# A change to a kernel

A Trainium2 kernel in raw Bass. Each change is traced through the code before it is run; then its result is given, and at the end why.

## The inputs

From the reference program:

~~~python
D_MODEL = 1024
BATCH = 1
SEQ = 256
DEPTH = 1
CHUNK = 64
CONV_DIM = D_MODEL
CONV_WIDTH = 31
GLA_HEADS = 4
GLA_DK = D_MODEL // 2
GLA_DV = D_MODEL
GLA_HK = GLA_DK // GLA_HEADS
GLA_HV = GLA_DV // GLA_HEADS
GATE_RANK = 16
GATE_TAU = 16.0
N_GROUPS = 8
EXPERTS_PER_GROUP = 8
N_EXPERTS = N_GROUPS * EXPERTS_PER_GROUP
TOP_K = 2
D_EXPERT = D_MODEL // 2
MOE_BLOCK = 128
LN_EPS = 1e-5
RMS_EPS = 1e-6
DEEPNORM_ALPHA = (2.0 * DEPTH) ** 0.25
DEEPNORM_BETA = (8.0 * DEPTH) ** -0.25
IN_SPLITS = (CONV_DIM, CONV_DIM, GLA_DK, GLA_DK, GLA_DV, GLA_DV, GATE_RANK, D_MODEL, D_MODEL)
D_IN_PROJ = sum(IN_SPLITS)
N_BRANCH = 4
BRANCH_W = D_MODEL // N_BRANCH
NEG_BIG = -1e30
LOG_FLOOR = 1e-30
HG_HEADS = 4
HG_DK = 128
HG_DV = BRANCH_W // HG_HEADS
POOL_WINDOWS = (2, 4, 8, 16)
POOL_GROUP = BRANCH_W // len(POOL_WINDOWS)
SA_HEADS = 4
SA_DH = BRANCH_W // SA_HEADS
IDX_HEADS = 8
IDX_DH = 64
TOPK_MAX = 256
Q_BLOCK = 128
N_MEM = 256
MEM_HEADS = 4
N_IN = sum(SPLIT_SIZES)
def setup_inputs(seed=0):
    out = dict(first_inputs(seed))
    for name, value in second_inputs(seed + 1).items():
        if name != "x":
            out[name + "_2"] = value
    return out
def setup_inputs(seed=0):
    import zlib
    import numpy as np
    out = dict(_drawn_inputs(seed))
    spreads = {}
    factors = {'b_in': 2.784,
     'conv_b': 3.034,
     'conv_ln_b': 4.501,
     'b_conv_out': 3.788,
     'b_gate_up': 2.757,
     'gla_norm_g': 2.8,
     'b_router_group': 5.668,
     'b_router_expert': 5.751,
     'norm_mem_2': 4.41}
    for name, (base, spread) in spreads.items():
        noise = np.random.default_rng([zlib.crc32(name.encode()), seed]).standard_normal(out[name].shape)
        drawn = base * np.exp(spread * noise) if base else spread * noise
        out[name] = __import__('jax').numpy.asarray(drawn.astype(out[name].dtype))
    for name, factor in factors.items():
        out[name] = (out[name] * factor).astype(out[name].dtype)
    return out
~~~

## The kernel

This version passes the check below. Parts that the changes do not touch are left out, as marked.

~~~python
from contextlib import ExitStack
import numpy as np
import concourse.bass as bass
from concourse import mybir
F32 = mybir.dt.float32
F32R = mybir.dt.float32r
I32 = mybir.dt.int32
ALU = mybir.AluOpType
ACT = mybir.ActivationFunctionType
AX = mybir.AxisListType.X
P = 128
T = 256
TT = T // P
D = 1024
DT = D // P
CHUNK = 64
NC = T // CHUNK
# ... lines 18 to 21 left out
NG, EPG, NE = 8, 8, 64
DE = 512
ET = DE // P
SLOTS = 32
# ... lines 26 to 28 left out
HH, HDV = 4, 64
# ... lines 30 to 32 left out
FT = FF // P
NSEL = 64
SLOT_COLS = 4096
RING = 6
RING2 = 4
# ... lines 38 to 57 left out
def columns(sizes):
    at, out = 0, {}
    for name, n in sizes.items():
        out[name] = (at, n)
        at += n
    return out, at
# ... lines 64 to 100 left out
class Banks:
    def __init__(self, sem, name):
        self.full = [sem(f"{name}_full{b}") for b in range(8)]
        self.free = [sem(f"{name}_free{b}") for b in range(8)]
        self.uses, self.place, self.turn = [0] * 8, {}, 0
    def take(self, pe, group):
        b = self.turn % 8
        self.turn += 1
        if self.uses[b]:
            pe.wait_ge(self.free[b], self.uses[b])
        self.uses[b] += 1
        self.place[group] = (b, self.uses[b])
        return b
    def wait_full(self, eng, group):
        b, n = self.place[group]
        eng.wait_ge(self.full[b], n)
        return b
    def wait_read(self, eng, group):
        b, n = self.place[group]
        eng.wait_ge(self.free[b], n)
    def free_of(self, group):
        return self.free[self.place[group][0]]
class Ring:
    def __init__(self, sem, name, slabs, slots, first=0):
        self.slots, self.first = slots, first
        self.landed = [sem(f"{name}_landed{s}") for s in range(slots)]
        self.slabs, self.last_group = slabs, {}
        self.index = {s: i for i, s in enumerate(slabs)}
        self.count = {}
        for i, s in enumerate(slabs):
            before = self.count[slabs[i - slots]] if i >= slots else 0
            self.count[s] = before + 16 * (2 if s.startswith("br") else 0 if s == "a0" else 1)
    def wait_landed(self, pe, slab):
        pe.wait_ge(self.landed[self.slot(slab)], self.count[slab])
        return self.slot(slab)
    def slot(self, slab):
        return (self.first + self.index[slab]) % self.slots
    def load(self, sp, banks, slab, dst, src):
        self.wait_free(sp, banks, slab)
        sp.dma_start(dst, src).then_inc(self.landed[self.slot(slab)], 16)
    def wait_free(self, sp, banks, slab):
        i = self.index[slab]
        if i >= self.slots:
            banks.wait_full(sp, self.last_group[self.slabs[i - self.slots]])
class Line:
    def __init__(self, eng):
        self.eng, self.count = eng, {}
    def done(self, ins, sem):
        ins.then_inc(sem, 1)
        self.count[sem.name] = self.count.get(sem.name, 0) + 1
        self.eng.wait_ge(sem, self.count[sem.name])
    def read(self, ins, banks, group):
        ins.then_inc(banks.free_of(group), 1)
        banks.wait_read(self.eng, group)
SLABS1 = ["a0", "g0", "a1", "g1", "k", "v0", "v1", "q", "r0", "r1", "ga0", "ga1", "gb0", "gb1",
          "go0", "go1", "co0", "co1", "wo0", "wo1"]
SLABS2 = (["mem", "z0", "z1", "z2", "z3", "z4", "z5", "gate1_0", "gate1_1", "gate3_0", "gate3_1", "br13",
           "gate0_0", "gate0_1", "gate2_0", "br02", "gate2_1", "o0", "o1"]
          + [f"ff{i}" for i in range(11)] + [f"dn{i}" for i in range(6)])
# ... lines 160 to 165 stand in the diff
        self.names, self.lines = {}, {}
        sb = lambda name, cols, dt=F32: ctx.enter_context(nc.sbuf_tensor(name, [P, cols], dt))
# ... lines 168 to 174 stand in the diff
        self.wf = sb("wf", DT * RANK)
        self.small = sb("small", GH * NC + GH)
        self.rowbuf = sb("rowbuf", DT * T)
        self.stats = sb("stats", NSTAT)
        self.rounds_int = sb("rounds_int", 1, I32)
        self.psum = ctx.enter_context(nc.psum_tensor("psum", [P, 8, 512], F32))
        self.banks1 = self.banks2 = Banks(self.sem, "bank")
        self.ring1 = Ring(self.sem, "ring1", SLABS1, RING2, first=RING1_FIRST)
        self.ring2 = Ring(self.sem, "ring2", SLABS2, RING2, first=RING2_FIRST)
    def sem(self, name):
        if name not in self.names:
            self.names[name] = self.ctx.enter_context(self.nc.semaphore(name))
        return self.names[name]
    def line(self, name, eng):
        return self.lines.setdefault(name, Line(eng))
    def A(self, slot, cols=2048, at=0):
        if slot >= 4:
            a = (slot - 4) * 2048 + at
            return self.shared[:, a:a + cols]
        return self.arena[:, slot * 2048 + at:slot * 2048 + at + cols]
    def parts(self, slot, cols=2048, at=0):
        a = (slot - 4) * 2048 + at
        return self.parts_of[:, a:a + cols]
# ... lines 198 to 202 left out
    def tiles(self, slot, n, w=T, at=0):
        return self.A(slot, n * w, at).rearrange("p (k t) -> p k t", k=n)
# ... lines 205 to 213 left out
    def row(self, name, at=0, n=None):
# ... lines 215 to 219 left out
    def gain(self, name):
# ... lines 221 to 223 left out
        buf, at = place[name]
# ... lines 225 to 241 left out
    def slab(self, slot, k=DT):
        return self.ring_cols(slot * SLOT_COLS, SLOT_COLS).rearrange("p (k n) -> p k n", k=k)
def pe_group(K, pe, banks, group, weights, acts, out=(slice(0, P), slice(0, T)), bias=None):
# ... lines 245 to 251 left out
    m.then_inc(banks.full[b], 1)
def keep_clocked(K, pe, banks, group, n):
# ... lines 254 to 256 left out
    m.then_inc(banks.full[b], 1)
    pe.drain().then_inc(banks.free[b], 1)
def pe_slab_tiles(K, pe, banks, ring, slab, groups, acts, first=0, last=True):
    w = K.slab(ring.wait_landed(pe, slab))
    for m, group in enumerate(groups):
        c = (first + m) * P
        pe_group(K, pe, banks, group, [w[:, k, c:c + P] for k in range(DT)], [acts[:, k, :] for k in range(DT)])
    if last:
        ring.last_group[slab] = groups[-1]
def pe_mean_by_tile(K, pe, banks, group, x, sem):
# ... lines 267 to 270 left out
    m.then_inc(banks.full[b], 1)
def turn_rows(K, pe, banks, name, rows, t):
    for half in range(2):
# ... lines 274 to 277 left out
        m.then_inc(banks.full[b], 1)
# ... lines 279 to 289 left out
def dve_centre(K, line, banks, group, x, sem):
    b = banks.wait_full(line.eng, group)
    for m in range(DT):
        ins = line.eng.tensor_tensor(x[:, m, :], x[:, m, :], K.psum[:, b, 0:T], ALU.subtract)
        if m < DT - 1:
            line.done(ins, K.sem(sem))
        else:
            line.read(ins, banks, group)
            line.eng.sem_inc(K.sem(sem), 1)
def three_passes(pe, out, w, x, start, stop):
    pe.matmul(out, w[0], x[0], start=start, stop=False)
    pe.matmul(out, w[0], x[1], start=False, stop=False)
    return pe.matmul(out, w[1], x[0], start=False, stop=stop)
# ... lines 303 to 313 left out
class InSplit:
    SLABS = ["g0", "a1", "g1", "k", "v0", "v1", "q", "r0", "r1", "ga0", "ga1"]
    ROWS = ("k", "v0", "v1")
    BUFS = 3
    def __init__(self, K):
        self.K = K
        self.x = [K.parts(s).rearrange("p (k t) -> p k t", k=DT) for s in (11, 15)]
        self.units = 4 * len(self.SLABS)
    def unit(self, slab):
        return 4 * self.SLABS.index(slab)
    def part(self, n, low):
        k = 2 if self.SLABS[n // 4] in self.ROWS else DT
        return self.K.parts(12 + n % self.BUFS, 1024, 1024 * low).rearrange("p (k n) -> p k n", k=k)
    def source(self, eng, n):
        slab, i = self.SLABS[n // 4], n % 4
        w = self.K.slab(self.K.ring1.wait_landed(eng, slab))
        return w[:, 2 * i:2 * i + 2, :] if slab in self.ROWS else w[:, :, i * P:(i + 1) * P]
    def wait_read(self, eng, n):
        slab, i = self.SLABS[n // 4], n % 4
        if slab not in self.ROWS:
            name = slab[:-1] if slab[-1] in "01" else slab
            self.K.banks1.wait_full(eng, f"{name}{i + (4 if slab[-1] == '1' else 0)}")
        elif i == 3:
            self.K.banks1.wait_full(eng, f"{slab}_{TT - 1}")
        else:
            eng.wait_ge(self.K.sem("rows_read"), 3 * self.ROWS.index(slab) + i + 1)
    def high(self, L, n):
        src = self.source(L.eng, n)
        if n >= self.BUFS:
            self.wait_read(L.eng, n - self.BUFS)
        L.done(L.eng.activation(self.part(n, 0), src, ACT.Copy), self.K.sem("in_high"))
    def low(self, L, n):
        src = self.source(L.eng, n)
        L.eng.wait_ge(self.K.sem("in_high"), n + 1)
        L.done(L.eng.tensor_tensor(self.part(n, 1), src, self.part(n, 0).bitcast(F32), ALU.subtract),
# ... lines 349 to 354 stand in the diff
    tiles = lambda name, a, n: [f"{name}{m}" for m in range(a, a + n)]
    q = K.tiles(5, GH)
# ... lines 357 to 362 left out
    for m in range(4):
        pe.wait_ge(S(f"first_in{m}"), 16)
        b = B.take(pe, f"a{m}")
        for j in range(DT):
            if m == 0 and j % 4 == 0:
                pe.wait_ge(S(f"x_in{j // 4}"), 16)
            ins = pe.matmul(K.psum[:, b, 0:T], w[:, m, j, :], x[:, j, :], start=(j == 0), stop=(j == DT - 1))
        ins.then_inc(B.full[b], 1)
    R.last_group["a0"] = "a3"
    split = InSplit(K)
    def slab_tiles(slab, name, a, some=range(4)):
        for m in some:
# ... lines 375 to 377 left out
            for j in range(DT):
                ins = three_passes(pe, K.psum[:, b, 0:T], [split.part(n, i)[:, j, :] for i in range(2)],
                                   [p[:, j, :] for p in split.x], j == 0, j == DT - 1)
            ins.then_inc(B.full[b], 1)
    pe.wait_ge(S("x_low"), DT)
    for slab, name, a in (("g0", "g", 0), ("a1", "a", 4), ("g1", "g", 4)):
# ... lines 384 to 388 left out
    def rows(slab, name, bias):
# ... lines 390 to 393 left out
        for i in range(4):
# ... lines 395 to 397 left out
            for t in range(TT):
                for j in range(2):
                    xt = [p[:, 2 * i + j, t * P:(t + 1) * P] for p in split.x]
                    ins = three_passes(pe, K.psum[:, banks[t], :], xt, [p[:, j, :] for p in w], False, i == 3 and j == 1)
                if i == 3:
                    ins.then_inc(B.full[banks[t]], 1)
            if i < 3:
                ins.then_inc(S("rows_read"), 1)
# ... lines 406 to 421 left out
    m.then_inc(B.full[b], 1)
    slab_tiles("q", "q", 0)
    pe.wait_ge(S("keys_decayed"), 1)
    for c in range(NC):
        t, r = c // 2, slice(CHUNK * (c % 2), CHUNK * (c % 2) + CHUNK)
        for pair in range(2):
# ... lines 428 to 431 left out
            m.then_inc(B.full[b], 1)
# ... lines 433 to 443 left out
        m.then_inc(B.full[b], 1)
    slab_tiles("ga0", "ga", 0, range(2))
    pe.wait_ge(S("o_squares"), 1)
    sq = K.tiles(10, DT)
    b = B.take(pe, "o_ms")
    for t in range(TT):
        for h in range(GH):
            c = t * GH + h
            for i in range(2):
                m = pe.matmul(K.psum[:, b, c:c + 1], sq[:, 2 * h + i, t * P:(t + 1) * P], K.c("j256")[:, 0:1],
                              start=(i == 0), stop=(i == 1))
    m.then_inc(B.full[b], 1)
    slab_tiles("ga0", "ga", 0, range(2, 4))
    pe.wait_ge(S("o_rstd"), 1)
    for pair in range(2):
        b = B.take(pe, f"o_rstd{pair}")
        for h in (2 * pair, 2 * pair + 1):
            for t in range(TT):
                c = 256 * (h % 2) + t * P
                m = pe.matmul(K.psum[:, b, c:c + P], K.stat("o_rstd", t * GH + h).to_broadcast([P, P]), K.c("ident"),
# ... lines 464 to 477 stand in the diff
    pe.wait_ge(S("conv_squares"), 1)
    pe_group(K, pe, B, "conv_var", [K.c("j1024")] * DT, [squares[:, j, :] for j in range(DT)])
    pe_slab_tiles(K, pe, B, R, "go1", tiles("go", 6, 2), y, first=2)
    pe.wait_ge(S("mem_squares"), 1)
# ... lines 482 to 507 stand in the diff
        if t:
            keep_clocked(K, pe, B, "clocked0", 5)
        pe.wait_ge(S("x1"), t + 1)
        turn_rows(K, pe, B, "turn_x", K.tiles(1, TT, D), t)
        b = B.take(pe, f"logits{t}")
        o = K.psum[:, b, 0:NG + NE]
# ... lines 514 to 517 left out
        pe.matmul(o, K.con[32:33, CON["ones"][0]:CON["ones"][0] + P], K.row("b_rt"), start=False, stop=True)\
          .then_inc(B.full[b], 1)
def block1_act(K, act):
    B, S, L = K.banks1, K.sem, K.line("act", act)
    ps = K.psum
# ... lines 523 to 525 left out
        L.read(act.activation(out, ps[rows, b, cols], func, bias=bias, scale=scale), B, group)
# ... lines 527 to 540 left out
        L.done(act.activation(flat, flat, ACT.Exp, scale=-1.0), S("soft_steps"))
        L.done(act.activation(flat, flat, ACT.Ln, bias=1.0), S("soft"))
    def outputs(slab, i):
        if slab in ("g0", "g1"):
# ... lines 545 to 560 left out
        elif slab in ("v0", "v1"):
# ... lines 562 to 567 left out
        elif slab in ("r0", "r1"):
            m = i + 4 * int(slab[1])
            evac(f"r{m}", K.tiles(7, DT)[:, m, :], ACT.Silu, bias=K.v("b_r", m))
        elif slab in ("ga0", "ga1"):
# ... lines 572 to 578 left out
    for n in range(split.units + split.BUFS):
        if n < split.units:
            split.high(L, n)
        done = n - split.BUFS
        if done < 0:
            continue
        slab, i = InSplit.SLABS[done // 4], done % 4
# ... lines 586 to 588 left out
        elif slab in ("r0", "r1") and i % 2:
            c = 2 * int(slab[1]) + i // 2
            evac(f"o{c}", o[:, :, c * CHUNK:(c + 1) * CHUNK], ACT.Copy, cols=slice(0, 512))
            if c == NC - 1:
                L.done(act.activation(K.A(10), K.A(4), ACT.Square), S("o_squares"))
        elif slab == "ga0" and i == 1:
            b = B.wait_full(act, "o_ms")
            L.read(act.activation(K.stat("o_rstd", 0, TT * GH), ps[:, b, 0:TT * GH], ACT.Sqrt, bias=K.c("rms_eps")),
# ... lines 597 to 606 stand in the diff
    act.wait_ge(S("conv_normed"), 1)
# ... lines 608 to 614 stand in the diff
        L.done(act.activation(K.stat("sd", t), K.stat("mean_var", 2 * t + 1), ACT.Sqrt, bias=K.c("ln_eps")), S("row_sd"))
        for half in range(2 - t):
            g = f"turn_x{t}_{half}"
            B.wait_full(act, g)
            L.read(act.activation(x1[:, 4 * half:4 * half + 4, t * P:(t + 1) * P], turned(K, B, "turn_x", t, half),
                                  ACT.Copy), B, g)
        b = B.wait_full(act, f"logits{t}")
        L.read(act.activation(router_views(K).logits[:, t, :], ps[:, b, 0:NG + NE], ACT.Copy), B, f"logits{t}")
    act.preload_act_table(ACT.Exp)
def block1_dve(K, dve):
    B, S, L = K.banks1, K.sem, K.line("dve", dve)
    ps = K.psum
# ... lines 627 to 635 left out
    conv = K.tiles(3, DT)
    cw = K.v("conv_w", 0, DT * CW).rearrange("p (k w) -> p k w", k=DT)
    taps, tap, after, turn = S("taps"), [0] * DT, [0] * DT, [0]
    def some_taps(tiles, n):
        for _ in range(n):
# ... lines 641 to 645 left out
            if w == 0:
                ins = dve.tensor_scalar(conv[:, m, :], u[:, m, 0:T], cw[:, m, 0:1], K.v("conv_b", m), ALU.mult, ALU.add)
            else:
                dve.wait_ge(taps, after[m])
                ins = dve.scalar_tensor_tensor(conv[:, m, :], u[:, m, w:w + T], cw[:, m, w:w + 1], conv[:, m, :],
                                               ALU.mult, ALU.add)
            ins.then_inc(taps, 1)
# ... lines 653 to 671 left out
    def next_state(c):
        if c == 0:
            B.wait_read(dve, "chunk_sum")
        for h in range(GH):
# ... lines 676 to 678 left out
            if c == 0:
                ins = dve.tensor_copy(state[:, h, :], kv)
            else:
                B.wait_full(dve, f"o{c - 1}")
                ins = dve.scalar_tensor_tensor(state[:, h, :], state[:, h, :], dec[:, h, c:c + 1], kv,
# ... lines 684 to 688 left out
        dve.sem_inc(S("state"), 1)
# ... lines 690 to 702 left out
    for n in range(split.units):
        split.low(L, n)
        done = n - split.BUFS
# ... lines 706 to 711 left out
        elif 8 <= done < 12:
# ... lines 713 to 715 left out
        elif n == 27:
            keys_decayed()
        elif n in (30, 32, 34, 36):
            next_state((n - 30) // 2)
        elif n in (39, 40):
# ... lines 721 to 723 left out
        elif n == 41:
            B.wait_read(dve, "o_ms")
            L.done(dve.reciprocal(K.stat("o_rstd", 0, TT * GH), K.stat("o_rstd", 0, TT * GH)), S("o_rstd"))
        if done >= 0:
# ... lines 728 to 737 stand in the diff
        B.wait_read(dve, f"gb{m}")
        L.read(dve.tensor_tensor(gb[:, m, :], ps[:, b, 0:T], gb[:, m, :], ALU.mult), B, f"go{m}")
    def gate_conv(m):
        b = B.wait_full(dve, f"co{m}")
        B.wait_read(dve, f"ga{m}")
        L.read(dve.scalar_tensor_tensor(ga[:, m, :], ps[:, b, 0:T], K.v("b_co", m), ga[:, m, :], ALU.add, ALU.mult),
               B, f"co{m}")
        L.done(dve.tensor_tensor(ga[:, m, :], ga[:, m, :], gb[:, m, :], ALU.add), S("merged1"))
    for m in range(4):
# ... lines 747 to 763 stand in the diff
            for j in (m - 1,) if m < DT - 1 else (m - 1, m):
                L.done(dve.scalar_tensor_tensor(mem[:, j, :], mem[:, j, :], K.v("n_mem", j), mem_rstd, ALU.mult,
                                                ALU.mult), S("mem_normed"))
        if m == 3:
            dve.wait_ge(S("x_rows_in"), 16)
            K.wait_gain(dve, "ln1_b")
            for t in range(TT):
                L.done(dve.scalar_tensor_tensor(x1[:, t, :], x1[:, t, :], ALPHA1, K.gain("b_out"), ALU.mult, ALU.add),
# ... lines 772 to 777 stand in the diff
        b = B.wait_full(dve, g)
        L.read(dve.tensor_tensor(x1[:, t, cols], ps[:, b, :], x1[:, t, cols], ALU.add), B, g)
        L.done(dve.bn_stats(K.stat("bn", 12 * t + 6 * s, 6), x1[:, t, cols]), S("dve_steps"))
    for t in range(TT):
# ... lines 782 to 784 left out
        L.done(dve.scalar_tensor_tensor(x1[:, t, :], x1[:, t, :], K.stat("mean_var", 2 * t), K.gain("ln1_g"),
                                        ALU.subtract, ALU.mult), S("dve_steps"))
# ... lines 787 to 793 left out
def block1_sp(K, sp):
    S, R, d = K.sem, K.ring1, K.d
# ... lines 796 to 808 left out
    def load(slab):
        if slab in IN_SLABS:
            src = d["w_in"][IN_SLABS.index(slab)]
        else:
            w = dict(co="w_conv_out", go="w_gla_out", wo="w_out")[slab[:2]]
            src = d[w][int(slab[2])]
        i = R.index[slab] - R.slots
        before = SLABS1[i] if i >= 0 else None
        if before in InSplit.SLABS:
            split.wait_low(sp, split.unit(before) + 3)
        elif before:
            R.wait_free(sp, K.banks1, slab)
        sp.dma_start(K.ring_cols(R.slot(slab) * SLOT_COLS, SLOT_COLS), src).then_inc(R.landed[R.slot(slab)], 16)
    load("g0")
    load_params(K, sp)
    sp.dma_start(K.wf[:, :], d["w_in_f"]).then_inc(S("params_in"), 16)
    for slab in SLABS1[2:-4]:
# ... lines 826 to 832 stand in the diff
    K.load_gain(sp, "b_out")
    for slab in SLABS1[-4:]:
        load(slab)
    K.banks1.wait_full(sp, "conv_var")
# ... lines 837 to 841 left out
    S, d = K.sem, K.d
# ... lines 843 to 847 left out
SLABS3 = [(name, cut) for name in ("w1", "w3", "w2") for cut in range(CUTS)]
RSLABS = 8
# ... lines 850 to 856 stand in the diff
        x = K.tiles(0, DT)
        x_rows = K.tiles(1, TT, D)
        total = K.tiles(2, TT, D)
# ... lines 860 to 871 left out
class MoeRing:
    def __init__(self, K):
        self.K = K
    def slab(self, i, k):
        place = PLACES[i % RSLABS]
        if place >= RING:
            cols = self.K.A(6 + 2 * (place - RING), SLOT_COLS)
        else:
            cols = self.K.ring_cols(place * SLOT_COLS, SLOT_COLS)
        return cols.rearrange("p (e k n) -> p e k n", e=QUAD, k=k)
    def landed(self, i):
        return self.K.sem(f"moe_landed{i % RSLABS}")
    def passed(self, i):
        return self.K.sem(f"moe_read{i % RSLABS}")
    def index(self, half, name, cut):
        return half * len(SLABS3) + SLABS3.index((name, cut))
    def wait_landed(self, eng, n, i):
        eng.wait_ge(self.landed(i), n * (16 * USES) + 16 * (i // RSLABS + 1))
    def wait_passed(self, eng, n, i):
        eng.wait_ge(self.passed(i), n * USES + i // RSLABS + FREED + 1)
def moe_pe(K, pe):
    S, ps, B = K.sem, K.psum, K.banks1
# ... lines 894 to 903 left out
    ring, bound = MoeRing(K), pe.alloc_register("pe_rounds")
    def quad(pair, half):
# ... lines 906 to 908 left out
        for part in range(2):
# ... lines 910 to 920 left out
        for name, bank in zip(("w1", "w3"), MOE_BANK["up"]):
            for cut in range(CUTS):
# ... lines 923 to 925 left out
                ring.wait_landed(pe, pair, i)
# ... lines 927 to 933 left out
                m.then_inc(ring.passed(i), 1)
# ... lines 935 to 945 left out
        for cut in range(CUTS):
            i = ring.index(half, "w2", cut)
            ring.wait_landed(pe, pair, i)
# ... lines 949 to 956 left out
            m.then_inc(ring.passed(i), 1)
# ... lines 958 to 969 left out
    pe.drain().then_inc(S("moe_over"), 1)
def moe_act(K, act):
    S, ps, B, L = K.sem, K.psum, K.banks1, K.line("act", act)
# ... lines 973 to 981 left out
    L.done(act.activation(K.A(2), K.A(1), ACT.Copy, scale=ALPHA1), S("total_added"))
    act.wait_ge(S("over"), 1)
    L.done(act.activation(W.over, W.over, ACT.Copy, accum_out=W.count), S("rounds_counted"))
    ring, bound = MoeRing(K), act.alloc_register("act_rounds")
    last_of = lambda half, name: ring.index(half, name, CUTS - 1)
    def quad(pair, half):
        n = pair * PAIR + half
        act.wait_ge(S("picked"), n * 2 + 2)
        act.activation(K.A(3, 512, 512), ps[:, MOE_BANK["pick"][1], :], ACT.Copy).then_inc(S("picked_act"), 1)
# ... lines 991 to 1041 left out
def moe_dve(K, dve):
    S, ps, B, L = K.sem, K.psum, K.banks1, K.line("dve", dve)
# ... lines 1044 to 1083 left out
    ring, bound = MoeRing(K), dve.alloc_register("dve_rounds")
    last_of = lambda half, name: ring.index(half, name, CUTS - 1)
    def quad(pair, q, half):
# ... lines 1087 to 1105 left out
        for j, bank in enumerate(MOE_BANK["put"]):
            dve.wait_ge(S("put"), n * 4 + j + 1)
            part = K.A(2, 512, 512 * j)
            dve.tensor_tensor(part, part, ps[:, bank, :], ALU.add).then_inc(S("total_added"), 1)
        dve.wait_ge(S("total_added"), n * 4 + 5)
    with dve.Fori(0, bound) as r:
# ... lines 1112 to 1114 left out
        ins = dve.tensor_scalar(K.A(5, TT * NE, 576), K.A(5, TT * NE, 576), -float(SLOTS), None, ALU.add)
# ... lines 1116 to 1132 left out
    S, B, W, L = K.sem, K.banks1, router_views(K), K.line("pool", pool)
# ... lines 1134 to 1139 left out
def moe_sp(K, sp):
    S, d = K.sem, K.d
    ring = MoeRing(K)
# ... lines 1143 to 1160 left out
    whole = PAIR * len(SLABS3)
# ... lines 1162 to 1172 left out
class Views2:
    def __init__(self, K):
        half = lambda s, h: K.tiles(s, HH, T, 1024 * h)
        pair = lambda s, q: K.tiles(s, 2, T, 512 * q)
        self.h, self.u = K.tiles(0, TT, D), K.tiles(1, DT)
        self.qf, self.key = half(2, 0), half(2, 1)
        self.b, self.logf = half(3, 0), half(3, 1)
        self.decay, self.qd = half(4, 0), half(4, 1)
        self.kd, self.att = half(5, 0), half(5, 1)
        self.prob = [pair(12, i) for i in range(4)]
        self.prob_t = [pair(13, i) for i in range(4)]
        self.hi, self.hg, self.pz, self.sq = (pair(6, i) for i in range(4))
        self.sk = K.A(7, T)
        self.sv = K.tiles(7, TT, ADH, 256)
        self.iq = K.tiles(7, 4, T, 384)
        self.ik = K.A(7, T, 1408)
        self.iw = K.tiles(7, TT, IH, 1664)
        self.rstd = K.A(7, T, 1680)
        self.stat = lambda a, n: K.A(7, n, 1936 + a)
        self.mq, self.mk, self.mv, self.ya = (pair(8, i) for i in range(4))
        self.gate = [K.A(14 + i // DT, T, T * (i % DT)) for i in range(GATES)]
        self.yb, self.yc, self.ym, self.relu1 = (pair(9, i) for i in range(4))
        self.mem = K.tiles(10, DT)
        self.score, self.work, self.not_kept, self.relu2 = (pair(10, i) for i in range(4))
        self.kdec = K.A(10, 1024).rearrange("p (t h k) -> p t h k", t=TT, h=HH)
        self.state = K.A(5, 3 * HH * HDV).rearrange("p (c h v) -> p c h v", c=3, h=HH)
        self.merged = K.rowbuf[:, :].rearrange("p (k t) -> p k t", k=DT)
        self.pool_w = K.wf[:, :].rearrange("p (g d) -> p g d", g=2)
UNITS_UP, UNITS = 2 * FT, 3 * FT
PART_BUFS = 4
class Split:
    def __init__(self, K):
        self.K = K
        whole = lambda s, n, at=0: K.parts(s, n * T, at).rearrange("p (k t) -> p k t", k=n)
        self.u = whole(4, DT), whole(5, DT)
        hid = K.parts(6, 2 * FT * T).rearrange("p (q f t) -> p q f t", q=2, f=FT)
        self.hidden = hid[:, 0], hid[:, 1]
        self.gated = K.arena[:, 2048:2048 + FT * T].rearrange("p (f t) -> p f t", f=FT)
    def part(self, n, low):
        return self.K.parts(12 + n % PART_BUFS, 1024, 1024 * low)
    def source(self, eng, n):
        K, R = self.K, self.K.ring2
# ... lines 1215 to 1221 left out
    def high(self, L, n):
        K, B, before = self.K, self.K.banks2, n - PART_BUFS
        src = self.source(L.eng, n)
        if before >= UNITS_UP:
            L.eng.wait_ge(K.sem("down_read"), before - UNITS_UP + 1)
        elif before >= 0:
            B.wait_full(L.eng, f"ff{before}")
        L.done(L.eng.activation(self.shaped(n, 0), src, ACT.Copy), K.sem("unit_high"))
    def low(self, L, n):
        K = self.K
        src = self.source(L.eng, n)
        L.eng.wait_ge(K.sem("unit_high"), n + 1)
        L.done(L.eng.tensor_tensor(self.shaped(n, 1), src, self.shaped(n, 0).bitcast(F32), ALU.subtract),
               K.sem("unit_low"))
def second_pe(K, pe):
    B, R, S, ps = K.banks2, K.ring2, K.sem, K.psum
# ... lines 1238 to 1255 left out
    for m in range(4):
        b = B.take(pe, f"hq{m}")
        for k in range(DT):
            if m == 0 and k % 4 == 0:
                pe.wait_ge(S("u"), 3 + k // 4)
            ins = pe.matmul(ps[:, b, 0:T], w[:, k, m * P:(m + 1) * P], x[:, k, :], start=(k == 0), stop=(k == DT - 1))
        ins.then_inc(B.full[b], 1)
# ... lines 1263 to 1268 left out
    def doubled(w, name, c):
# ... lines 1270 to 1274 left out
        m.then_inc(B.full[b], 1)
    def level(i):
# ... lines 1277 to 1279 left out
        for t in range(TT):
# ... lines 1281 to 1284 left out
            m.then_inc(B.full[b], 1)
    def scores(name, h, q, keys):
# ... lines 1287 to 1290 left out
        m.then_inc(B.full[b], 1)
    def turn_probs(name, h):
# ... lines 1293 to 1298 left out
        m.then_inc(B.full[b], 1)
# ... lines 1300 to 1311 left out
        R.last_group[slab] = f"br{i}_{DT - 1}"
# ... lines 1313 to 1317 left out
    pe_slab_tiles(K, pe, B, R, "z3", names("pz", 0, 2) + names("sq", 0, 2), x)
    level(2)
    pe_slab_tiles(K, pe, B, R, "z4", names("iq", 0, 3), x, first=1, last=False)
    w = K.slab(R.slot("z4"))
    doubled(w, "sk", 0)
    rows(w, "sv", 64, 64)
    R.last_group["z4"] = "sv1"
    level(3)
    pe_slab_tiles(K, pe, B, R, "z5", ["iq3"], x, last=False)
    w = K.slab(R.slot("z5"))
# ... lines 1328 to 1332 left out
    R.last_group["z5"] = "mq1"
    level(4)
    gates(1, 0)
    level(5)
# ... lines 1337 to 1343 stand in the diff
            m = pe.transpose(ps[:, b, h * P:(h + 1) * P], V.kd[:, h, t * P:(t + 1) * P], K.c("ident"))
        m.then_inc(B.full[b], 1)
# ... lines 1346 to 1353 left out
    for c in range(NC - 1):
        t, r = c // 2, slice(CHUNK * (c % 2), CHUNK * (c % 2) + CHUNK)
        b = B.take(pe, f"hkv{c}")
# ... lines 1357 to 1359 left out
        m.then_inc(B.full[b], 1)
# ... lines 1361 to 1364 left out
    gates(3, 1)
    for g in ("mk0", "mk1", "mq0", "mq1"):
# ... lines 1367 to 1373 stand in the diff
        r = slice(64 * (h % 2), 64 * (h % 2) + 64)
        b = B.take(pe, f"ho{h}")
# ... lines 1376 to 1382 left out
        m.then_inc(B.full[b], 1)
# ... lines 1384 to 1415 left out
    for s in range(2):
        w = K.slab(R.wait_landed(pe, f"o{s}"))
        for t in range(TT):
            b = B.take(pe, f"oz{t}_{s}")
            for k in range(DT):
                if s == t == 0:
                    pe.wait_ge(S("merged"), 3 * DT + k + 1)
                m = pe.matmul(ps[:, b, :], V.merged[:, k, t * P:(t + 1) * P], w[:, k, :], start=(k == 0),
                              stop=(k == DT - 1))
            m.then_inc(B.full[b], 1)
# ... lines 1426 to 1429 left out
    sp = Split(K)
    for n in range(UNITS_UP):
# ... lines 1432 to 1438 left out
        m.then_inc(B.full[b], 1)
    down = {(t, half): B.take(pe, f"dn{t}_{half}") for t in range(TT) for half in range(2)}
    def down_tile(f, t):
        n = UNITS_UP + f
        for half in range(2):
            cols = slice(512 * half, 512 * half + 512)
            ins = three_passes(pe, ps[:, down[t, half], :], [p[:, f, t * P:(t + 1) * P] for p in sp.hidden],
                               [sp.part(n, i)[:, cols] for i in range(2)], f == 0, f == FT - 1)
            if f == FT - 1:
                ins.then_inc(B.full[down[t, half]], 1)
        return ins
    for f in range(FT):
        pe.wait_ge(S("unit_low"), UNITS_UP + f + 1)
        pe.wait_ge(S("hidden_low"), f + 1)
        ins = down_tile(f, 0)
# ... lines 1454 to 1457 left out
def second_act(K, act):
    B, S, ps, L = K.banks2, K.sem, K.psum, K.line("act", act)
    V = Views2(K)
    def evac(group, out, func=ACT.Copy, bias=0.0, scale=1.0, rows=slice(0, P), cols=slice(0, T), sem=None):
        b = B.wait_full(act, group)
        L.read(act.activation(out, ps[rows, b, cols], func, bias=bias, scale=scale), B, group)
    def squares(out, src, sem):
        L.done(act.activation(out, src, ACT.Square), S(sem))
# ... lines 1466 to 1514 left out
    def gates(i, half):
        for m in range(4 * half, 4 * half + 4):
            n = seen[0]
            seen[0] += 1
            if n >= GATES:
                act.wait_ge(S("merged"), n - GATES + 1)
            evac(f"gate{i}_{m}", V.gate[n % GATES], ACT.Sigmoid)
    level_exp(4)
# ... lines 1523 to 1531 stand in the diff
        evac(f"keys_t{t}", K.A(10, 512, 512 * t), cols=slice(0, 512))
    for g in range(4):
# ... lines 1534 to 1555 left out
    sp = Split(K)
    act.wait_ge(S("merged"), 4 * DT)
# ... lines 1558 to 1598 left out
def second_dve(K, dve):
    B, S, ps, L = K.banks2, K.sem, K.psum, K.line("dve", dve)
# ... lines 1601 to 1610 left out
    for t in range(TT):
        for half in range(2):
# ... lines 1613 to 1617 left out
            dve.sem_inc(S("u"), 1)
# ... lines 1619 to 1622 left out
    dve.sem_inc(S("lb_below"), 1)
# ... lines 1624 to 1635 left out
    dve.sem_inc(S("forget"), 1)
    for h in range(HH):
        B.wait_read(dve, f"hq{h}")
    dve.sem_inc(S("decayed"), 2)
    def softmax(name, masked):
        mx = V.stat(8, 2 * AH)
        for h in range(AH):
# ... lines 1643 to 1652 left out
            dve.sem_inc(S(f"{name}_below"), 1)
# ... lines 1654 to 1660 left out
    def merge(i):
        for m in range(DT):
# ... lines 1663 to 1669 left out
            dve.sem_inc(S("merged"), 1)
            count[0] += 1
    def pooling():
# ... lines 1673 to 1675 left out
        src = z
        for i, w in enumerate((1, 2, 4, 8)):
# ... lines 1678 to 1684 left out
            src = dst
# ... lines 1686 to 1697 left out
    def keep_largest():
        top = V.stat(16, 8)
        for t in range(TT):
            for i in range(NSEL // 8):
                src = V.score if i == 0 else V.work
# ... lines 1703 to 1708 left out
        dve.sem_inc(S("kept"), 1)
# ... lines 1710 to 1715 left out
    def decay_level(n):
# ... lines 1717 to 1721 left out
        dve.sem_inc(S("level_below"), 1)
# ... lines 1723 to 1726 left out
    def add_level(n):
        mask = K.c2("level")[:, n * P:(n + 1) * P]
        for t in range(TT):
            g = f"level{n}_{t}"
            b = B.wait_full(dve, g)
            part = att[:, 512 * t:512 * t + 512]
            out = part if n == LEVEL_ORDER[0] else K.A(10, 512)
            heads = lambda a: a.rearrange("p (h s) -> p h s", h=HH)
            L.read(dve.tensor_tensor(heads(out), heads(ps[:, b, :]), wide(mask, HH), ALU.mult), B, g)
            if n != LEVEL_ORDER[0]:
                tt(part, part, out, ALU.add)
    decay_level(0)
    add_level(LEVELS - 1)
    for n in range(LEVELS - 1):
# ... lines 1741 to 1754 stand in the diff
    whole = d_all.rearrange("p (h c s) -> p h c s", h=HH, c=NC)
    for c in range(NC - 1):
        b = B.wait_full(dve, f"hkv{c}")
        for h in range(HH):
            kv = ps[:, b, h * HDV:(h + 1) * HDV]
            out = V.state[:, c, h, :]
            if c == 0:
                ins = dve.tensor_copy(out, kv)
            else:
                ins = dve.scalar_tensor_tensor(out, V.state[:, c - 1, h, :], whole[:, h, c, CHUNK - 1:CHUNK], kv,
                                               ALU.mult, ALU.add)
            if h == HH - 1:
                L.read(ins, B, f"hkv{c}")
            else:
                L.done(ins, step)
        dve.sem_inc(S("hstate"), 1)
# ... lines 1771 to 1783 left out
    sp = Split(K)
# ... lines 1785 to 1788 left out
    for s in range(2):
        for t in range(TT):
# ... lines 1791 to 1796 left out
            else:
                dve.wait_ge(S("row_sd"), ROW_SD["post"] + t + 1)
                L.done(dve.reciprocal(K.stat("rstd", t), K.stat("sd", t)), step)
                for half in range(2):
                    dve.sem_inc(B.free_of(f"oz{t}_{half}"), 1)
# ... lines 1802 to 1806 left out
    for t in range(TT):
        for half in range(2):
# ... lines 1809 to 1811 left out
            part = [p[:, 4 * half:4 * half + 4, t * P:(t + 1) * P] for p in sp.u]
            L.read(dve.tensor_tensor(part[1], ps[:, b, :].rearrange("p (k t) -> p k t", k=4), part[0].bitcast(F32),
                                     ALU.subtract), B, g)
            dve.sem_inc(S("u_low"), 1)
    for n in range(PART_BUFS, UNITS):
        sp.low(L, n)
        f = n - PART_BUFS - FT
        if 0 <= f < FT:
# ... lines 1820 to 1823 left out
            dve.sem_inc(S("hidden"), 1)
# ... lines 1825 to 1844 left out
def second_sp(K, sp):
    S, R, B, d = K.sem, K.ring2, K.banks2, K.d
    by_tile = lambda w: w.rearrange("(k p) n -> p k n", p=P)
    def load(slab, src, k=DT):
# ... lines 1849 to 1859 left out
    def branches(first):
        src = d["w_branch_2"].rearrange("(a b) (k p) n -> b p a k n", b=2, p=P)[first]
        slab = f"br{first}{first + 2}"
        R.wait_free(sp, B, slab)
        view = K.slab(R.slot(slab), 4)
        for a in range(2):
            sp.dma_start(view[:, 2 * a:2 * a + 2, :], src[:, a]).then_inc(R.landed[R.slot(slab)], 16)
# ... lines 1867 to 1878 left out
    def load_split(i, slab, src, k):
        slot = R.slot(slab)
        if i < RING2:
            R.wait_free(sp, B, slab)
        else:
            sp.wait_ge(S("unit_low"), 4 * (i - RING2 + 1))
        sp.dma_start(K.slab(slot, k)[:, 0:src.shape[1], :], src).then_inc(R.landed[slot], 16)
# ... lines 1886 to 1941 left out
        K = Chip(nc, ctx, d)
# ... lines 1943 to 1983 left out
~~~

## The check

Each version is built for the chip and then run in the instruction-level simulator with its race detector on. The run must end, and the outputs must be finite and agree with the reference within bounds. A version can fail by a data race, a semaphore race, a deadlock, NaN or inf, wrong values, a read of memory that it has not written, or a refusal by the build. The simulator fills memory that was never written with NaN and refuses most reads of bytes that still belong to an earlier tile.

## Change 1, to the kernel above

~~~diff
--- before.py
+++ after.py
@@ -160,6 +160,8 @@
 IN_SLABS = ["g0", "a1", "g1", "k", "v0", "v1", "q", "r0", "r1", "ga0", "ga1", "gb0", "gb1"]
 IN_COLS = dict(a0=O_A, a1=O_A + 512, g0=O_G, g1=O_G + 512, k=O_K, q=O_Q, v0=O_V, v1=O_V + 512,
                r0=O_R, r1=O_R + 512, ga0=O_GA, ga1=O_GA + 512, gb0=O_GB, gb1=O_GB + 512)
+GLA_CONV = dict(gla_in=1, conv_sum=2, conv_centred=3)
+HGRN_END = dict(att_done=1, end_below=2, keys_end=3)
 class Chip:
     def __init__(self, nc, ctx, d):
         self.nc, self.ctx, self.d = nc, ctx, d
@@ -168,7 +170,9 @@
         with nc.sbuf_tensor("shared", [P, SHARED_COLS], F32) as self.shared:
             pass
         self.parts_of = sb("parts", SHARED_COLS, F32R)
-        self.ring = sb("ring", RING2 * SLOT_COLS)
+        with nc.sbuf_tensor("ring", [P, RING2 * SLOT_COLS], F32) as self.ring:
+            pass
+        self.ring_parts = sb("ring_parts", RING2 * SLOT_COLS, F32R)
         self.arena = sb("arena", 4 * 2048)
         self.con = sb("con", NCON)
         self.vec = sb("vec", NVEC)
@@ -349,6 +353,33 @@
                self.K.sem("in_low"))
     def wait_low(self, eng, n):
         eng.wait_ge(self.K.sem("in_low"), n + 1)
+class OutSplit:
+    UNITS = [(slab, i) for slab in ("co1", "wo0", "wo1") for i in range(4)]
+    BUFS = 8
+    def __init__(self, K):
+        self.K = K
+        whole = lambda s: K.parts(s).rearrange("p (k t) -> p k t", k=DT)
+        self.conv, self.merged = (whole(7), whole(6)), (whole(9), whole(8))
+    def columns(self, slab, i):
+        return (slice(0, DT), slice(i * P, i * P + P)) if slab == "co1" else (slice(2 * i, 2 * i + 2), slice(0, 512))
+    def part(self, n, low):
+        slab, i = self.UNITS[n]
+        k, c = self.columns(slab, i)
+        if low:
+            at = self.K.ring1.slot(slab) * SLOT_COLS
+            return self.K.ring_parts[:, at:at + SLOT_COLS].rearrange("p (k n) -> p k n", k=DT)[:, k, c]
+        return self.K.parts(12 + n % self.BUFS // 2, 1024, 1024 * (n % 2)).rearrange("p (k n) -> p k n", n=c.stop - c.start)
+    def high(self, L, n):
+        slab, i = self.UNITS[n]
+        k, c = self.columns(slab, i)
+        src = self.K.slab(self.K.ring1.wait_landed(L.eng, slab))[:, k, c]
+        if n >= self.BUFS:
+            self.K.banks1.wait_full(L.eng, f"co{4 + n - self.BUFS}")
+        L.done(L.eng.activation(self.part(n, 0), src, ACT.Copy), self.K.sem("out_high"))
+    def low(self, L, n):
+        L.eng.wait_ge(self.K.sem("out_high"), n + 1)
+        L.done(L.eng.tensor_tensor(self.part(n, 1), self.part(n, 1).bitcast(F32), self.part(n, 0).bitcast(F32),
+                                   ALU.subtract), self.K.sem("out_low"))
 def block1_pe(K, pe):
     B, R, S = K.banks1, K.ring1, K.sem
     x = K.tiles(0, DT)
@@ -464,14 +495,12 @@
                               start=True, stop=True)
         m.then_inc(B.full[b], 1)
     slab_tiles("ga1", "ga", 4)
-    for i in (0, 1):
-        pe.drain().then_inc(S(f"moe_read{i}"), FREED)
     for s in range(2):
         pe_slab_tiles(K, pe, B, R, f"gb{s}", tiles("gb", 4 * s, 4), x)
-    pe.wait_ge(S("gla_in"), 1)
+    pe.wait_ge(S("gla_conv"), GLA_CONV["gla_in"])
     y = K.tiles(7, DT)
     pe_slab_tiles(K, pe, B, R, "go0", tiles("go", 0, 4), y)
-    pe.wait_ge(S("conv_sum"), 1)
+    pe.wait_ge(S("gla_conv"), GLA_CONV["conv_sum"])
     conv, squares = K.tiles(3, DT), K.tiles(1, DT)
     pe_group(K, pe, B, "conv_mean", [K.c("j1024")] * DT, [conv[:, j, :] for j in range(DT)])
     pe_slab_tiles(K, pe, B, R, "go1", tiles("go", 4, 2), y, last=False)
@@ -482,26 +511,36 @@
     pe_group(K, pe, B, "mem_ms", [K.c("j1024")] * DT, [K.tiles(6, DT)[:, j, :] for j in range(DT)])
     pe.wait_ge(S("conv_act"), DT)
     cu = K.tiles(4, DT)
-    for s in range(2):
-        pe_slab_tiles(K, pe, B, R, f"co{s}", tiles("co", 4 * s, 4), cu)
-        pe.drain().then_inc(S(f"moe_read{2 + s}"), FREED)
-        if s == 0:
-            pe.drain().then_inc(S("moe_read4"), FREED)
-    m8 = K.tiles(8, DT)
+    pe_slab_tiles(K, pe, B, R, "co0", tiles("co", 0, 4), cu)
+    pe.drain().then_inc(S("moe_read0"), FREED)
+    out = OutSplit(K)
+    pe.wait_ge(S("cu_low"), 1)
+    for n in range(4):
+        b = B.take(pe, f"co{4 + n}")
+        pe.wait_ge(S("out_low"), n + 1)
+        for j in range(DT):
+            ins = three_passes(pe, K.psum[:, b, 0:T], [out.part(n, i)[:, j, :] for i in range(2)],
+                               [p[:, j, :] for p in out.conv], j == 0, j == DT - 1)
+        ins.then_inc(B.full[b], 1)
+    R.last_group["co1"] = "co7"
+    for i in (1, 2):
+        pe.drain().then_inc(S(f"moe_read{i}"), FREED)
     for t in range(TT):
         for s in range(2):
-            w = K.slab(R.wait_landed(pe, f"wo{s}"))
             b = B.take(pe, f"wo{t}_{s}")
             for j in range(DT):
+                n = 4 + 4 * s + j // 2
+                if t == 0:
+                    pe.wait_ge(S("out_low"), n + 1)
                 if s == t == 0:
-                    pe.wait_ge(S("merged1"), j + 1)
-                ins = pe.matmul(K.psum[:, b, :], m8[:, j, t * P:(t + 1) * P], w[:, j, :], start=(j == 0),
-                                stop=(j == DT - 1))
+                    pe.wait_ge(S("merged_low"), j + 1)
+                ins = three_passes(pe, K.psum[:, b, :], [p[:, j, t * P:(t + 1) * P] for p in out.merged],
+                                   [out.part(n, i)[:, j % 2, :] for i in range(2)], j == 0, j == DT - 1)
             ins.then_inc(B.full[b], 1)
             if t == TT - 1:
                 R.last_group[f"wo{s}"] = f"wo1_{s}"
-                pe.drain().then_inc(S(f"moe_read{5 + s}"), FREED)
-    pe.drain().then_inc(S("moe_read7"), FREED)
+    for i in range(3, RSLABS):
+        pe.drain().then_inc(S(f"moe_read{i}"), FREED)
     V = moe_views(K)
     pe.wait_ge(S("router_in"), 16)
     for t in range(TT):
@@ -597,10 +636,13 @@
                    B, "o_ms")
     for m in range(DT):
         evac(f"gb{m}", K.tiles(9, DT)[:, m, :], ACT.Sigmoid, bias=K.v("b_gb", m))
+    out = OutSplit(K)
+    for n in range(8):
+        out.high(L, n)
     act.wait_ge(S("second_in"), 32)
     L.done(act.activation(K.A(6), K.A(10), ACT.Square), S("mem_squares"))
     act.preload_act_table(ACT.Sqrt)
-    act.wait_ge(S("conv_centred"), 1)
+    act.wait_ge(S("gla_conv"), GLA_CONV["conv_centred"])
     L.done(act.activation(K.A(1), K.A(3), ACT.Square), S("conv_squares"))
     act_std(K, L, B, "conv_var", K.rstd(0), "ln_eps")
     act.preload_act_table(ACT.Silu)
@@ -608,7 +650,15 @@
     for m in range(DT):
         L.done(act.activation(K.tiles(4, DT)[:, m, :], K.tiles(3, DT)[:, m, :], ACT.Silu,
                               bias=K.v("cln_b", m), scale=K.v("cln_g", m)), S("conv_act"))
+    B.wait_full(act, "go7")
+    L.done(act.activation(out.conv[0], K.tiles(4, DT), ACT.Copy), S("cu_high"))
     act_std(K, L, B, "mem_ms", K.A(5, T, 1756), "rms_eps")
+    for m in range(DT):
+        if m >= 4:
+            out.high(L, 4 + m)
+        act.wait_ge(S("merged1"), m + 1)
+        L.done(act.activation(out.merged[0][:, m, :], K.tiles(8, DT)[:, m, :], ACT.Copy), S("merged_high"))
+    act.preload_act_table(ACT.Sqrt)
     x1 = K.tiles(0, DT)
     for t in range(TT):
         act.wait_ge(S("ln1_stats"), t + 1)
@@ -728,10 +778,10 @@
             some_taps(range(min(done + 1, 4) if done < 8 else min(done - 3, DT)), pace)
     for pair in range(2):
         norm_heads(pair)
-    dve.sem_inc(S("gla_in"), 1)
+    dve.sem_inc(S("gla_conv"), 1)
     some_taps(range(DT), CW * DT)
     dve.wait_ge(taps, CW * DT)
-    dve.sem_inc(S("conv_sum"), 1)
+    dve.sem_inc(S("gla_conv"), 1)
     ga, gb = K.tiles(8, DT), K.tiles(9, DT)
     def gate_gla(m):
         b = B.wait_full(dve, f"go{m}")
@@ -747,17 +797,35 @@
         gate_gla(m)
     b = B.wait_full(dve, "conv_mean")
     L.read(dve.tensor_tensor(conv, conv, wide(ps[:, b, 0:T], DT), ALU.subtract), B, "conv_mean")
-    dve.sem_inc(S("conv_centred"), 1)
+    dve.sem_inc(S("gla_conv"), 1)
     for m in (4, 5):
         gate_gla(m)
+    out = OutSplit(K)
+    for n in range(2):
+        out.low(L, n)
     dve_rstd(K, L, B, "conv_var", K.rstd(0))
     L.done(dve.tensor_tensor(conv, conv, wide(K.rstd(0), DT), ALU.mult), S("conv_normed"))
     for m in (6, 7):
         gate_gla(m)
+    for n in range(2, 4):
+        out.low(L, n)
+    B.wait_read(dve, "mem_ms")
+    dve.wait_ge(S("cu_high"), 1)
+    L.done(dve.tensor_tensor(out.conv[1], K.tiles(4, DT), out.conv[0].bitcast(F32), ALU.subtract), S("cu_low"))
     x1, W = K.tiles(1, TT, D), router_views(K)
     mem, mem_rstd = K.tiles(10, DT), K.A(5, T, 1756)
+    def merged_low(m):
+        dve.wait_ge(S("merged_high"), m + 1)
+        L.done(dve.tensor_tensor(out.merged[1][:, m, :], ga[:, m, :], out.merged[0][:, m, :].bitcast(F32), ALU.subtract),
+               S("merged_low"))
     for m in range(DT):
         gate_conv(m)
+        if m:
+            merged_low(m - 1)
+        if m < 4:
+            out.low(L, 4 + m)
+        elif m > 4:
+            out.low(L, 3 + m)
         if m == 0:
             dve_rstd(K, L, B, "mem_ms", mem_rstd)
         else:
@@ -772,6 +840,8 @@
                        S("dve_steps"))
             for a in (W.group8, W.expert8):
                 L.done(dve.memset(a, NO_VALUE), S("dve_steps"))
+    merged_low(DT - 1)
+    out.low(L, 11)
     def add_out(t, s):
         cols = slice(512 * s, 512 * s + 512)
         g = f"wo{t}_{s}"
@@ -826,7 +896,7 @@
         load(slab)
     sp.wait_ge(S("o_squares"), 1)
     sp.dma_start(moe_views(K).w_router, d["w_router"].rearrange("(k p) n -> p k n", p=P)).then_inc(S("router_in"), 16)
-    sp.wait_ge(S("gla_in"), 1)
+    sp.wait_ge(S("gla_conv"), GLA_CONV["gla_in"])
     K.banks1.wait_full(sp, "ga7")
     sp.dma_start(K.A(11, NCON2), d["consts2"]).then_inc(S("second_in"), 16)
     sp.dma_start(K.tiles(10, DT), d["mem"].rearrange("(k p) t -> p k t", p=P)).then_inc(S("second_in"), 16)
@@ -850,7 +920,7 @@
 PAIR = 2
 USES = PAIR * len(SLABS3) // RSLABS
 FREED = 2
-PLACES = (4, 5, 2, 3, 6, 0, 1, 7)
+PLACES = (2, 3, 6, 4, 5, 0, 1, 7)
 MOE_BANK = dict(pick=(0, 1), turn_sel=2, up=(3, 4), turn_h=5, down=(6, 7), put=(0, 1, 3, 4))
 def moe_views(K):
     class V:
@@ -1337,7 +1407,7 @@
     gates(1, 1)
     level(6)
     gates(3, 0)
-    pe.wait_ge(S("keys_end"), 1)
+    pe.wait_ge(S("hgrn_end"), HGRN_END["keys_end"])
     for t in range(TT):
         b = B.take(pe, f"keys_t{t}")
         for h in range(HH):
@@ -1367,7 +1437,7 @@
         B.wait_read(pe, g)
     for h in range(AH):
         scores("ms", h, V.mq, lambda h, r: V.mk[r, h // 2, :])
-    pe.wait_ge(S("att_done"), 1)
+    pe.wait_ge(S("hgrn_end"), HGRN_END["att_done"])
     pe.wait_ge(S("hstate"), NC - 1)
     att = K.A(5, 1024, 1024).rearrange("p (t h s) -> p t h s", t=TT, h=HH)
     for h in range(HH):
@@ -1523,9 +1593,9 @@
     gates(1, 0)
     level_exp(5)
     gates(1, 1)
-    act.wait_ge(S("end_below"), 1)
+    act.wait_ge(S("hgrn_end"), HGRN_END["end_below"])
     L.done(act.activation(K.A(4, 1024), K.A(4, 1024), ACT.Exp), S("end_exp"))
-    act.wait_ge(S("keys_end"), 1)
+    act.wait_ge(S("hgrn_end"), HGRN_END["keys_end"])
     L.done(act.activation(K.A(4, 1024), K.A(3, 1024), ACT.Exp), S("start_exp"))
     gates(3, 0)
     for t in range(TT):
@@ -1741,14 +1811,14 @@
         add_level(n)
         if n < LEVELS - 2:
             decay_level(n + 1)
-    dve.sem_inc(S("att_done"), 1)
+    dve.sem_inc(S("hgrn_end"), 1)
     v = lambda a: a.rearrange("p (c s) -> p c s", s=CHUNK)
     end = v(b_all)[:, :, CHUNK - 1:CHUNK]
     tt(v(d_all), end.to_broadcast([P, HH * NC, CHUNK]), v(b_all), ALU.subtract)
-    dve.sem_inc(S("end_below"), 1)
+    dve.sem_inc(S("hgrn_end"), 1)
     dve.wait_ge(S("end_exp"), 1)
     tt(K.A(5, 1024), K.A(2, 1024, 1024), d_all, ALU.mult)
-    dve.sem_inc(S("keys_end"), 1)
+    dve.sem_inc(S("hgrn_end"), 1)
     dve.wait_ge(S("start_exp"), 1)
     tt(K.A(4, 1024, 1024), K.A(2, 1024), d_all, ALU.mult)
     pooling()
~~~

### Trace

**Step 1, the hunks in order.**
- Two threshold tables, `GLA_CONV` and `HGRN_END`.
- `self.ring` becomes a temporary F32 tensor, and `ring_parts` (F32R, same size) is allocated after it.
- New class `OutSplit`: units for co1, wo0, wo1; high halves in parts 12 to 15, low halves in place in the ring; conv pair in slots 7/6, merged pair in 9/8; semaphores `out_high`, `out_low`.
- PE: drains for `moe_read0/1` removed after ga1; waits renamed to `gla_conv`; co1 and wo become three-pass; the MoE release points move.
- ACT: eight `high` calls after gb, then `cu_high`, four more `high` calls, `merged_high`, a Sqrt preload.
- DVE: `gla_conv` increments, twelve `low` calls, `cu_low`, `merged_low`.
- SP: one wait renamed. `PLACES` permuted.
- Second block: three semaphores become `hgrn_end`.

**Step 2, aliasing of the ring.** `with nc.sbuf_tensor("ring", ...) as self.ring: pass` frees the bytes before `sb("ring_parts", ...)` takes an equal size. Nothing is allocated between them, and `shared`/`parts` have the same construction. SBUF growth is zero. `ring_cols` is left out, so its handle is unseen.

**Step 3, shapes and slots.** `12 + n % 8 // 2` gives 12,12,13,13,14,14,15,15 for n=0..7, with offset 0 or 1024. n=0 has k 0:8, columns 0:128, which is 1024. n=4 has k 0:2, columns 0:512, also 1024. n=8..11 reuse 12 and 13. The old code freed place 2 after co0, 3 after co1, 0 and 1 after wo0 and wo1. That agrees with ring indices 16..19 mod 4 if `RING1_FIRST` is 2 mod 4, so low parts lie in slots 3, 0, 1. All operands start at partition 0, so two-input DVE instructions stay in one quadrant. Matmul operands are F32R, written as F32R by ACT or DVE.

**Step 4, are parts 12 to 15 free at `out.high(0)`?** InSplit has x in 11 and 15 and its buffers in 12..14, read by PE through ga7. ACT reaches `high` after evacuating gb7. The Trainium skill (TensorE page) states that matmuls start and complete in program order, so ga7 is finished once gb7 is full. The removed `moe_read0/1` drains no longer let MoE data into these places early; places 4 and 5 are now ring entries 3 and 4, released after wo.

**Step 5, does ACT block on wo0 forever?** `high(4)` waits for wo0 landed. SP loads wo0 after go3 is full. PE reaches go3 after `gla_conv >= 1`, which DVE raises after `norm_heads`. The take of go0..go3 wants banks whose readers precede this point. SP's own path needs `gla_conv >= 1`, ga7, and gb slabs finished. None needs `mem_squares`, which ACT issues later. `load_gain` is unseen, but its call has not moved. No cycle appears.

**Step 6, the conv pair.** `B.wait_full(act, "go7")` precedes the write of slot 7, so PE has finished reading y. DVE waits `B.wait_read(dve, "mem_ms")` before writing slot 6, so the memory squares have been consumed; ACT does `act_std` right after `cu_high`, without a wait on DVE in between. `cu_low` needs `cu_high` 1. PE waits `cu_low` 1 before co4. The co0 slab reads slot 4, which nobody rewrites here.

**Step 7, in-place low in the ring.** `low(n)` waits `out_high >= n+1`; ACT's high(n) has read the slab by then, and its `wait_landed` followed the DMA. Low order on DVE: 0,1; 2,3; then 4 at m=0, 5, 6, 7 at m=3, none at m=4, 8 at m=5, 9, 10 at m=7, and 11 after the loop. Each unit is visited once, in order, so the counts match `n+1`.

**Step 8, buffer reuse.** ACT at m=4 does high(8), waiting for co4 full; at m=7 high(11) waits co7. These buffers held units 0..3, read by groups co4..co7 exactly. wo units 4..7 sit in 14 and 15, untouched.

**Step 9, merged pair.** `gate_conv(m)` adds gb[m] into ga[m], then increments `merged1`. ACT waits `merged1 >= m+1` and overwrites gb[m] in slot 9, tile m only. DVE's `merged_low(m-1)` waits `merged_high >= m` and rewrites ga[m-1] in place. First trip: DVE does gate 0, low 4, rstd; ACT writes high 0. Middle, m=5: DVE does gate 5, then needs `merged_high` 5. ACT at m=4 needs wo1 landed (after go7), co4 full, `merged1` 5, all earlier. Last: `merged_low(7)` after the loop needs `merged_high` 8, for which ACT needs `merged1` 8, already raised. No cycle.

**Step 10, PE banks and waits.** Takes run go0..3, conv_mean, go4, go5, conv_var, go6, go7, mem_ms, co0..7, wo. Thus co4 reuses conv_var's bank, co5 go6's, co7 mem_ms's, wo0_0 co0's; each has a reader ahead of need. co4..7 need `out_low` 1..4, all raised before `gate_conv(0)`. For wo at t=0, s=0, j=7, n=7; s=1 gives n=8..11. At t=1 the parts are ready already. Operand order gives high·high + high·low + low·high, with start at j=0 and stop at j=7.

**Step 11, early MoE release.** `moe_read0` follows co0 and maps to place 2, co0's slot. `moe_read1,2` follow co7: place 3 (co1 slot) and place 6 (slots 6, 7). DVE's read of slot 7 ended before `cu_low`. The drain waits for idle PE. Indices 3..7 map to 4,5,0,1,7 and are all released after wo1_1. SP meets them in ascending order. Every index gets FREED once, so `wait_passed` thresholds are unchanged. Whether the left-out `moe_sp` tail hardcodes a place cannot be seen.

**Step 12, merged semaphores.** `gla_conv` is raised three times by DVE in program order: gla_in, conv_sum, conv_centred. Values 1, 2, 3 match. `hgrn_end` is raised at att_done, end_below, keys_end; ACT waits 2 then 3, PE 3 then 1. `end_exp` is awaited between increments 2 and 3, and ACT's wait for 2 suffices. Could a different increment satisfy a wait? All increments are ordered on one engine. Names: six added, six replaced by two, net plus two; the total is not visible.

**Step 13, ACT tables and names.** Copy sits in every table set by the Trainium skill's ScalarE page, and Sqrt is preloaded before the row deviations. `OutSplit` reads `RSLABS` nowhere; PE reads it at call time, after the module has defined it.

**Step 14, weighing.** No fault followed from the printed lines. The riskiest new access is ACT's overwrite of gb tiles in slot 9, closed by `act.wait_ge(S("merged1"), m + 1)`; next is high(8..11), closed by the `co{4 + n - self.BUFS}` wait. Residual doubt lies in the semaphore total and in unseen uses of `PLACES`. The forecast is a pass.

Verdict before the run: it passes the check (chance of passing: 80 in 100).

### Result

The version read memory that it had not written, or went out of bounds.

~~~text
RuntimeError: Attempt to read data for sbuf tensor ring_parts (id: 9) accessed memory that's potentially conflicting with
  - ring (line 173, 
~~~

## Trying a fix

The message, cut after "line 173,", refuses a read through `ring_parts` (id 9) of bytes that still belong to `ring`. Line 173 of the failing version allocates `ring`. The weight slabs likely reach the chip through `ring_cols` as `ring`, for the message names that owner. `OutSplit.high` reads them through `slab`, but the new `OutSplit.low` reads its minuend as `self.part(n, 1).bitcast(F32)`, a view of `ring_parts`, before anything was written under that name. `low(0)` is the first such read. A repair has to read the raw slab through `slab` and keep only the result in `ring_parts`, as `InSplit.low` keeps source and part apart. Loading through `ring_parts` instead would break the plain reads. The other new pairs read `tiles` as plain F32 and `parts` only after writing them, so they need nothing.

~~~diff
--- before.py
+++ after.py
@@ -378,6 +378,9 @@
         L.done(L.eng.activation(self.part(n, 0), src, ACT.Copy), self.K.sem("out_high"))
     def low(self, L, n):
+        slab, i = self.UNITS[n]
+        k, c = self.columns(slab, i)
+        src = self.K.slab(self.K.ring1.wait_landed(L.eng, slab))[:, k, c]
         L.eng.wait_ge(self.K.sem("out_high"), n + 1)
-        L.done(L.eng.tensor_tensor(self.part(n, 1), self.part(n, 1).bitcast(F32), self.part(n, 0).bitcast(F32),
+        L.done(L.eng.tensor_tensor(self.part(n, 1), src, self.part(n, 0).bitcast(F32),
                                    ALU.subtract), self.K.sem("out_low"))
 def block1_pe(K, pe):
~~~

The minuend is now read under the name that the load wrote, and the difference claims the same bytes for `ring_parts`, which the matmuls read. Shapes match `high`. The added wait on `landed` precedes a wait that already implies it, so it adds no cycle, space or semaphore. The remaining risk is that co1's column units interleave under two names, should ownership be coarser than bytes, or that a later fault was hidden. A pass is likely. Chance of passing: 82 in 100.

The patched version was refused by the build.

~~~text
DOES NOT COMPILE: (TensorTensor: I-6942)Source Kernel "kernel:"File "kernel.py",line 384 [INTERNAL_ERROR] [NCC_IBIR228] State buffer allocation failed: total size of tensors that need to be allocated in state buffer to execute I-6942 exceeds state buffer per-partition capacity.
Total accessed bytes per partition: 229384
Tensor details:
ring: 65536 Bytes per Partition and total of: 8388608 Bytes in SB
parts: 98304 Bytes per Partition and total of: 12582912 Bytes in SB
ring_parts: 65536 Bytes per Partition and total of: 8388608 Bytes in SB
SB partition size: 229376
[cut]
~~~

### A second try, on top of the first

The build stopped the first try, so its cause was not put to the test; its patch fell short, because the new operand brought this refusal. The subtraction in `OutSplit.low` now names three tensors, and the build counts each whole: `ring` 65536, `parts` 98304 and `ring_parts` 65536 make 229376, all of the partition. The total of 229384 holds 8 bytes more, which the list does not name. That `ring` and `ring_parts` share bytes does not lower the sum. Before, the instruction named only two. A repair must keep the plain source and the F32R result, but name less memory. One F32R tensor per ring slot does so: 65536 + 98304 + 16384 = 180224. The other new instructions name at most two of the large tensors; `shared` with `parts` is 196608.

~~~diff
--- before.py
+++ after.py
@@ -173,5 +173,5 @@
         with nc.sbuf_tensor("ring", [P, RING2 * SLOT_COLS], F32) as self.ring:
             pass
-        self.ring_parts = sb("ring_parts", RING2 * SLOT_COLS, F32R)
+        self.ring_parts = [sb(f"ring_parts{s}", SLOT_COLS, F32R) for s in range(RING2)]
         self.arena = sb("arena", 4 * 2048)
         self.con = sb("con", NCON)
@@ -367,6 +367,5 @@
         k, c = self.columns(slab, i)
         if low:
-            at = self.K.ring1.slot(slab) * SLOT_COLS
-            return self.K.ring_parts[:, at:at + SLOT_COLS].rearrange("p (k n) -> p k n", k=DT)[:, k, c]
+            return self.K.ring_parts[self.K.ring1.slot(slab)][:, :].rearrange("p (k n) -> p k n", k=DT)[:, k, c]
         return self.K.parts(12 + n % self.BUFS // 2, 1024, 1024 * (n % 2)).rearrange("p (k n) -> p k n", n=c.stop - c.start)
     def high(self, L, n):
~~~

Four tensors of 4096 columns follow each other where `ring` was freed, so slot s likely keeps its bytes and the space total is unchanged. The three operands now come to 180224 bytes, under the limit even with the 8 extra. No instruction or semaphore is added. The remaining risk is the unrun part: interleaved ownership of co1's columns under two names, or a later fault that the first one hid. A pass is more likely than not. Chance of passing: 82 in 100.

The patched version passed the check.

The run confirms the two patches together. `ring_parts0` to `ring_parts3` were not run without the new source operand. The check passed, but the patched version was not run on a chip. The subtraction still takes the same bytes and writes its result to the same place, so the program does the same work and only the checks are satisfied. Both three-pass products stay. The added `wait_landed` in `low` is redundant, since `out_high` already implies it. The body of `ring_cols` is left out, but no diff changes it and the kernel used it before `ring_parts` existed, so it cannot return `ring_parts`; that it returns `ring` rests on the owner that the message names.

## Why change 1 failed

The rule comes from the stated check: most reads of bytes that still belong to an earlier tile are refused. Before the change the weights of co1 and wo were read by plain matmuls through `K.slab(...)`, and no second tensor lay over the ring.

The build adds a second rule, shown by its refusal: the tensors that one instruction accesses are summed at their full size per partition, even where two share bytes, and the sum must fit the partition.

Only the checker objects to the first read: both names give the same 4-byte data, and `out_high` orders DVE after the slab landed. The repair satisfies ownership tracking and the build's sum and moves no data differently. No run on a chip is shown.

The trace in hindsight. Step 7 went wrong. It treated the in-place subtraction as a question of order alone: `low(n)` waits for `out_high`, "ACT's high(n) has read the slab by then". That settles when the bytes are ready, but not under which name they are read.

Step 2 had noted that `with nc.sbuf_tensor("ring", ...) as self.ring:` frees the bytes before `ring_parts` takes them, yet it counted only SBUF growth and cited `shared`/`parts` as the same construction. Zero growth does not settle what one instruction may name, which the first try then met.

The printed `InSplit.low` and `Split.low` showed the difference. Their source comes from `self.source(...)`, which in `InSplit` is printed as the slab view, and the only operand read with `.bitcast(F32)` is the high part, already written by `high`. Step 14 was therefore wrong to say that no fault followed from the printed lines, and it ranked the overwrite of slot 9 as the riskiest access instead of this read. The slot, buffer, bank and semaphore counts in steps 3, 8, 10 and 12 recount correctly.

To carry over. When a change lays a second tensor name over bytes that another name fills, check for each operand read under the new name that those bytes were last written under that name. A semaphore that orders the accesses does not satisfy the simulator's ownership check. Then add up the full sizes of the tensors that one instruction names, because the build counts shared bytes once for each name.
